# A change to a kernel

A Trainium2 kernel in Tile. Each change is traced through the code before it is run; then its result is given, and at the end why.

## The inputs

From the reference program:

~~~python
D_MODEL = 1024
BATCH = 1
SEQ = 256
DEPTH = 2
DEC_BATCH = 1
DEC_SEQ = 1024
PAST_LEN = 256
GRID_W = 64
N_HEADS = 8
N_KV = 2
HEAD_DIM = 64
GQA_G = N_HEADS // N_KV
ATT_W = N_HEADS * HEAD_DIM
KV_W = N_KV * HEAD_DIM
WINDOW = 128
BLOCK = 128
ROPE_BASE = 10000.0
LRU_W = 512
LRU_BLOCKS = 8
LRU_BD = LRU_W // LRU_BLOCKS
LRU_CONV = 4
LRU_C = 8.0
FNET_GROUPS = 4
FNET_W = 512
FNET_GD = FNET_W // FNET_GROUPS
HY_W = 512
HY_ORDER = 2
HY_CONV = 3
HY_BANDS = 16
HY_EMB = 1 + 2 * HY_BANDS
HY_HID = 64
HY_FILT = 2 * HY_ORDER * HY_W
HY_DECAY_MIN = math.log(100.0) / 1.5
HY_DECAY_MAX = math.log(100.0) / 0.3
EVEN_IN = ATT_W + 2 * KV_W + 2 * LRU_W
EVEN_OUT = ATT_W + LRU_W
ODD_IN = FNET_W + (HY_ORDER + 1) * HY_W
ODD_OUT = FNET_W + HY_W
D_FF = 4 * D_MODEL
N_MOD = 6
N_EVEN = (DEPTH + 1) // 2
N_ODD = DEPTH // 2
EPS = 1e-6
NEG = -1e30
kernel_name = 'hybrid_diffusion_prefix_step'
~~~

The reference program's inputs, by name, type and shape:

~~~text
x_prompt: float32 [1, 256, 1024]
x_sample: float32 [1, 1024, 1024]
c: float32 [1, 1024]
cache_k: float32 [1, 1, 256, 2, 64]
cache_v: float32 [1, 1, 256, 2, 64]
state_lru: float32 [1, 1, 2, 512]
c_ctx: float32 [1024]
mod_w: float32 [2, 1024, 6144]
mod_b: float32 [2, 6144]
norm_mix: float32 [2, 1024]
norm_mlp: float32 [2, 1024]
norm_final: float32 [1024]
mlp_w1: float32 [2, 1024, 4096]
mlp_w2: float32 [2, 4096, 1024]
ev_w_in: float32 [1, 1024, 1792]
ev_w_out: float32 [1, 1024, 1024]
attn_sink: float32 [1, 8]
lru_conv_w: float32 [1, 4, 512]
lru_conv_b: float32 [1, 512]
lru_w_r: float32 [1, 2, 8, 64, 64]
lru_b_r: float32 [1, 2, 512]
lru_w_i: float32 [1, 2, 8, 64, 64]
lru_b_i: float32 [1, 2, 512]
lru_lambda: float32 [1, 2, 512]
od_w_in: float32 [1, 1024, 2048]
od_w_out: float32 [1, 1024, 1024]
hy_conv_w: float32 [1, 3, 1536]
hy_conv_b: float32 [1, 1536]
hy_w1: float32 [1, 33, 64]
hy_b1: float32 [1, 64]
hy_w2: float32 [1, 64, 64]
hy_b2: float32 [1, 64]
hy_w3: float32 [1, 64, 2048]
hy_freq: float32 [1, 2, 64]
hy_log_decay: float32 [1, 2048]
hy_bias: float32 [1, 2, 512]
~~~

## The kernel

This version passes the check below. Parts that the changes do not touch are left out, as marked.

~~~python
import contextlib
import math
import numpy as np
import concourse.bass as bass
from concourse import mybir
F32 = mybir.dt.float32
F32R = mybir.dt.float32r
AF = mybir.ActivationFunctionType
ALU = mybir.AluOpType
AX = mybir.AxisListType
PSUM = bass.MemoryType.PSUM
DRAM = bass.MemoryType.DRAM
D = 1024
LP = 256
LS = 1024
NT = LP + LS
KD = D // 128
CH = [(0, 256, 0), (256, 512, 1), (768, 512, 1)]
HC = [(0, 258), (258, 512), (770, 512)]
HW = 1282
SLOTS = 32
EPS = 1e-6
RC = math.sqrt(0.5)
MAGIC = 12582912.0
TWO_PI = 2.0 * math.pi
C1 = 6.28125
C2 = TWO_PI - C1
FWD = {0: 0, 4: 1, 1: 2, 2: 5, 3: 8}
INV = {0: 11, 4: 13, 1: 15, 2: 18, 3: 21}
NBLK = 24
def _hi(a):
    u = np.ascontiguousarray(a, dtype=np.float32).view(np.uint32).astype(np.uint64)
    u = (u + 0x7FF + ((u >> 12) & 1)) & 0xFFFFF000
    return u.astype(np.uint32).view(np.float32)
def _split(a):
    h = _hi(a.astype(np.float32))
    l = _hi((a - h.astype(np.float64)).astype(np.float32))
    return h, l
# ... lines 39 to 41 left out
    def ph(f0):
        return 2 * np.pi * b[:, None] * (f0 + 8 * f[None, :]) / 2048.0
# ... lines 44 to 73 left out
def _const_arrays():
# ... lines 75 to 79 left out
    for L in (LS, LP):
# ... lines 81 to 85 left out
    for L in (LS, LP):
# ... lines 87 to 91 left out
        zs.append(np.concatenate([tn[:, None], np.cos(a), -np.sin(a)], axis=1).T)
    c["zt"] = np.concatenate([zs[0], zs[1], zs[0][:, ::-1], zs[1][:, ::-1]], axis=1).astype(np.float32)
    tn = np.zeros((128, 2, 10))
    for d in range(2):
        for tt in range(10):
            L, t0 = (LS, tt * 128) if tt < 8 else (LP, (tt - 8) * 128)
            t = t0 + np.arange(128)
            if d:
                t = L - 1 - t
            tn[:, d, tt] = -(t.astype(np.float32) / np.float32(L))
    c["ntn"] = tn.astype(np.float32)
    pos = np.arange(LS)
    row, col = (pos // 64).astype(np.float32), (pos % 64).astype(np.float32)
    inv = (np.float32(10000.0) ** (-np.arange(16, dtype=np.float32) / np.float32(16))).astype(np.float32)
    cs, sn = np.zeros((64, LS)), np.zeros((64, LS))
    for a, pp in enumerate((row, col)):
        ang = (pp[:, None] * inv[None, :]).astype(np.float32).astype(np.float64)
        for hlf in range(2):
            sl = slice(a * 32 + hlf * 16, a * 32 + hlf * 16 + 16)
            cs[sl] = np.cos(ang).T
            sn[sl] = np.sin(ang).T * (1 if hlf else -1)
    c["rope"] = np.stack([np.tile(cs, (2, 1)), np.tile(sn, (2, 1))], axis=1).astype(np.float32)
    j, q = np.meshgrid(np.arange(128), np.arange(128))
# ... lines 115 to 125 left out
def _pack(i):
    def A(x):
        return np.asarray(x)
# ... lines 129 to 138 left out
    def tiles(w):
        K, M = w.shape
        return w.reshape(K // 128, 128, M // 128, 128).transpose(2, 1, 0, 3).reshape(M // 128, 128, K)
# ... lines 142 to 159 left out
    def cht(v):
        return v.reshape(v.shape[:-1] + (v.shape[-1] // 128, 128))
    sm = []
    cw = cht(A(i["lru_conv_w"])[0])
    sm.append(cw.transpose(2, 1, 0).reshape(128, 16))
    sm.append(cht(A(i["lru_conv_b"])[0]).T)
    for n in ("lru_b_r", "lru_b_i", "lru_lambda", "state_lru"):
        sm.append(cht(A(i[n]).reshape(2, 512)).transpose(2, 1, 0).reshape(128, 8))
    o["lrus"] = np.concatenate(sm, axis=1)
    g = np.zeros((4, 128, 2, 2, 128), np.float32)
    for t, n in enumerate(("lru_w_r", "lru_w_i")):
        w = A(i[n])[0]
        for j in range(4):
# ... lines 173 to 177 left out
    o["hys"] = np.concatenate([hw.reshape(128, 36), hb], axis=1)
    o["hw1"] = A(i["hy_w1"])[0]
    w2 = A(i["hy_w2"])[0]
    bd = np.zeros((128, 128), np.float32)
    bd[:64, :64] = w2
    bd[64:, 64:] = w2
    o["hw2"] = bd
    w3 = A(i["hy_w3"])[0]
    o["hw3"] = np.concatenate([w3, w3], axis=0).reshape(128, 2, 2, 512)
    v = np.stack([A(i["hy_b1"])[0], A(i["hy_freq"])[0, 0], A(i["hy_b2"])[0], A(i["hy_freq"])[0, 1]], axis=1)
    o["hv"] = np.concatenate([v, v], axis=0)
    o["hld"] = A(i["hy_log_decay"]).reshape(1, 2, 2, 512)
    o["hbias"] = cht(A(i["hy_bias"])[0]).transpose(2, 0, 1).reshape(128, 8)
    return {k: np.ascontiguousarray(v, dtype=np.float32) for k, v in o.items()}
def f(ap):
    return ap.bitcast(F32)
def build(tc, a, out, dbg=None):
    nc = tc.nc
    V, S, G, T = nc.vector, nc.scalar, nc.gpsimd, nc.tensor
    ld = nc.sync.dma_start
    dbg = dbg or {}
    root = contextlib.ExitStack()
    cp = root.enter_context(tc.tile_pool(name="cp", bufs=1))
    tp = root.enter_context(tc.tile_pool(name="tp", bufs=4))
    wp = root.enter_context(tc.tile_pool(name="wp", bufs=2))
    gp = root.enter_context(tc.tile_pool(name="gp", bufs=SLOTS))
    dp = root.enter_context(tc.tile_pool(name="dp", bufs=1, space=DRAM))
    psum = {}
    def open_banks():
        st = contextlib.ExitStack()
        psum["b"] = st.enter_context(tc.tile_pool(name="pb", bufs=6, space=PSUM))
        psum["t"] = st.enter_context(tc.tile_pool(name="pt", bufs=2, space=PSUM))
        psum["st"] = st
    def slot(name, shape, dt=F32):
        return gp.tile(shape, dt, tag="g", name=name)
    def tmp(name, shape=(128, 512)):
        return tp.tile(list(shape), F32, tag="t", name=name)
    def bank():
        return psum["b"].tile([128, 512], F32, tag="b", name="pb")
    def tbank():
        return psum["t"].tile([128, 512], F32, tag="t", name="pt")
    def const(name, shape):
        t = cp.tile(shape, F32, name="c_" + name)
        ld(t, a[name])
        return t
    ident = const("ident", [128, 128])
    sel = const("sel", [128, 2])
    cc = const("cc", [128, 8, 2])
    mb = const("mb", [128, 2, 48])
    gn = const("gn", [128, 5, 8])
    ones = cp.tile([128, 128], F32, name="ones")
    G.memset(ones, 1.0)
    kscr = dp.tile([2, 5, 2, 128, 1024], F32, name="kscr")
    kscp = dp.tile([2, 2, 2, 128, 512], F32, name="kscp")
    xscr = dp.tile([8, 128, NT], F32, name="xscr")
    cscr = dp.tile([2, 1024], F32, name="cscr")
    qscr = dp.tile([4, 128, NT], F32, name="qscr")
    lscr = dp.tile([2, 2, 128, 1283], F32, name="lscr")
    yscr = dp.tile([8, 128, NT], F32, name="yscr")
    fscr = dp.tile([128, 10, 512], F32, name="fscr")
    x1scr = dp.tile([128, 10, 512], F32, name="x1scr")
    x2scr = dp.tile([4, 128, NT], F32, name="x2scr")
    def sub(eng, o, x, y):
        eng.tensor_tensor(o, x, y, ALU.subtract)
    def split(src, hi, lo, eng=None):
        S.copy(hi, src)
        sub(eng or V, lo, src, f(hi))
    def mm3(ps, seq):
        n = len(seq) * 3
        i = 0
        for (wh, wl), (mh, ml) in seq:
            for w, m in ((wh, mh), (wh, ml), (wl, mh)):
                T.matmul(ps, w, m, start=(i == 0), stop=(i == n - 1))
                i += 1
    st = slot("silu", [128, 8, 32])
    mod = [[cp.tile([128, 8, 2], F32, name=f"mod{l}{i}") for i in range(6)] for l in range(2)]
    macc = cp.tile([128, 6, 2, 8, 2], F32, name="macc")
    sg = cp.tile([128, 8, 2], F32, name="sg")
# ... lines 256 to 265 left out
    def modulation_pe(i):
        mss = []
        for jj in range(2):
            ps = tbank()
            for h in range(2):
                for kk in range(2):
                    w = wp.tile([128, 4, 256], F32, tag="wr", name="mw")
                    ld(w.rearrange("p k c -> p (k c)"), a["mw"][4 * i + 2 * jj + h, kk])
                    for g in range(4):
                        T.matmul(ps[32 * g:32 * g + 32, 256 * h:256 * h + 256], st[:, 4 * kk + g, :], w[:, g, :],
                                 start=(kk == 0), stop=(kk == 1))
            ms = tmp("ms")
            S.copy(ms, ps)
            mss.append(ms)
        p2 = tbank()
        for c in range(8):
            T.matmul(p2[:, 2 * c:2 * c + 2], mss[c // 4][:, 128 * (c % 4):128 * (c % 4) + 128], sel, start=True, stop=True)
        V.tensor_tensor(mod[0][i], p2[:, 0:16].rearrange("p (c s) -> p c s", s=2),
                        mb[:, 0, 8 * i:8 * i + 8].unsqueeze(2).to_broadcast([128, 8, 2]), ALU.add)
    def modulation(l, which):
        for hf in range(2):
            cb = cp.tile([128, 2, 512], F32, tag="cb", name="cb")
            for s_ in range(2):
                ld(cb[:, s_], cscr[s_:s_ + 1, 512 * hf:512 * hf + 512].to_broadcast([128, 512]))
            for i in which:
                for c2 in range(4):
                    w = wp.tile([128, 2, 512], F32, tag="wr", name="mt")
                    ld(w.rearrange("p c k -> p (c k)"), a["mt"][l, i, hf, c2])
                    for c in range(2):
                        j = tmp("mj")
                        for s_ in range(2):
                            V.scalar_tensor_tensor(j if s_ == 0 else w[:, c], w[:, c], 1.0, cb[:, s_], ALU.mult, ALU.mult,
                                                   accum_out=macc[:, i, hf, 2 * c2 + c, s_:s_ + 1])
                    yield
        for i in which:
            m = mod[l][i]
            V.tensor_tensor(m, macc[:, i, 0], macc[:, i, 1], ALU.add)
            V.tensor_tensor(m, m, mb[:, l, 8 * i:8 * i + 8].unsqueeze(2).to_broadcast([128, 8, 2]), ALU.add)
        yield
    def drain(g):
        for _ in g:
            pass
    def pull(g, n=1):
        for _ in range(n):
            next(g, None)
    def mkcoef(name, l, sc, gi):
        t = cp.tile([128, 8, 2], F32, name=name)
        V.tensor_scalar(t, mod[l][sc], 1.0, None, ALU.add)
        V.tensor_tensor(t, t, gn[:, gi].unsqueeze(2).to_broadcast([128, 8, 2]), ALU.mult)
        return t
    def load_tab(cls, inv, where):
        t0 = (INV if inv else FWD)[cls]
        nb = (2 if inv else 1) if cls in (0, 4) else 3
        r = []
        for i in range(nb):
            if where == "g":
                t = slot("tab", [128, 2, 512], F32R)
            else:
                tag = ("wr", "wh", "wl")[i]
                t = wp.tile([128, 2, 512], F32R, tag=tag, name="tab")
            G.dma_start(t, a["dft"][:, t0 + i])
            r.append(t)
        return r
    def sp2(src, name, eng=None):
        hi, lo = slot(name + "h", [128, 2, 512], F32R), slot(name + "l", [128, 2, 512], F32R)
        split(src, hi, lo, eng)
        return hi, lo
    def fwd_mm(ps, cls, tab, Ar, Ai, ri, m):
        seq = []
        for kt in range(2):
            def tb(blk, c0):
                return tab[blk][:, 0, kt * 256 + c0:kt * 256 + c0 + 128], tab[blk][:, 1, kt * 256 + c0:kt * 256 + c0 + 128]
            ar = (Ar[0][:, kt, :], Ar[1][:, kt, :])
            if cls in (0, 4):
                seq.append((tb(0, 128 * ri), ar))
            else:
                ai = (Ai[0][:, kt, :], Ai[1][:, kt, :])
                if ri == 0:
                    seq += [(tb(0, 128 * m), ar), (tb(1, 128 * m), ai)]
                else:
                    seq += [(tb(0, 128 * m), ai), (tb(2, 128 * m), ar)]
        mm3(ps, seq)
    def s4(name):
        return slot(name, [128, 2, 512])
    rcol = cp.tile([128, 2, 2, 4], F32, name="rcol")
    hbias = const("hbias", [128, 8])
    def hidden():
        sm = slot("fsm", [128, 216])
        hw2, hv, ntn, hw1 = sm[:, 0:128], sm[:, 128:132], sm[:, 132:152], sm[0:33, 152:216]
        zt = [slot(f"zt{d}", [33, NT]) for d in range(2)]
        ld(hw1, a["hw1"])
        ld(hv, a["hv"])
        for d in range(2):
            ld(zt[d], a["zt"][:, NT * d:NT * d + NT])
        ld(hw2, a["hw2"])
        ld(ntn, a["ntn"].rearrange("p d t -> p (d t)"))
        hid = None
        for lay in range(2):
            t1 = slot("sa", [128, NT])
            new = slot(f"hid{lay}", [128, NT])
            for c0, n in ((0, 512), (512, 512), (1024, 256)):
                ps = bank()
                if lay == 0:
                    for d in range(2):
                        T.matmul(ps[64 * d:64 * d + 64, 0:n], hw1, zt[d][:, c0:c0 + n], start=True, stop=True)
                else:
                    T.matmul(ps[:, 0:n], hw2, hid[:, c0:c0 + n], start=True, stop=True)
                t = t1[:, c0:c0 + n]
                V.tensor_scalar(t, ps[:, 0:n], hv[:, 2 * lay:2 * lay + 1], hv[:, 2 * lay + 1:2 * lay + 2], ALU.add, ALU.mult)
                k = slot("sn", [128, 2, 512])
                k1, k2 = k[:, 0, 0:n], k[:, 1, 0:n]
                G.tensor_scalar(k2, t, 1.0 / TWO_PI, MAGIC, ALU.mult, ALU.add)
                G.tensor_scalar(k1, k2, MAGIC, -C1, ALU.subtract, ALU.mult)
                G.tensor_scalar(k2, k2, MAGIC, -C2, ALU.subtract, ALU.mult)
                V.tensor_tensor(t, t, k1, ALU.add)
                V.tensor_tensor(t, t, k2, ALU.add)
                G.tensor_scalar(t, t, 3.1415925, -3.1415925, ALU.min, ALU.max)
                S.activation(new[:, c0:c0 + n], t, AF.Sin)
            hid = new
        hst = []
        for d in range(2):
            own, oth = slice(64 * d, 64 * d + 64), slice(64 - 64 * d, 128 - 64 * d)
            t = slot(f"hst{d}", [128, NT], F32R)
            S.copy(t[own], hid[own])
            sub(V, t[oth], hid[own], f(t[own]))
            hst.append(t)
        return hst, ntn
    class Filt:
        pass
    def filt_begin(n):
        o = Filt()
        o.n, o.E, o.O = n, {}, {}
        o.ed = s4("ed")
        ld(o.ed, a["hld"][:, :, n].to_broadcast([128, 2, 512]))
        S.activation(o.ed, o.ed, AF.Exp)
        r = s4("w3r")
        ld(r, a["hw3"][:, :, n])
        o.w3 = sp2(r, "w3")
        return o
    def filt_gen(o, q, hst, ntn):
        e, od = s4("E"), s4("O")
        o.E[q], o.O[q] = e, od
        for b in range(2):
            tt = (2 * q + b + 8) % 10
            w = s4("win")
            for d in range(2):
                S.activation(w[:, d], o.ed[:, d], AF.Exp, scale=ntn[:, 10 * d + tt:10 * d + tt + 1])
                ps = bank()
                for i in range(2):
                    T.matmul(ps, hst[d][:, tt * 128:tt * 128 + 128], o.w3[i][:, d], start=(i == 0), stop=(i == 1))
                V.tensor_tensor(w[:, d], ps, w[:, d], ALU.mult)
            G.tensor_tensor(e[:, b], w[:, 0], w[:, 1], ALU.add)
            (G if b and q % 2 else V).tensor_tensor(od[:, b], w[:, 0], w[:, 1], ALU.subtract)
    def filt_stats(o):
        n = o.n
        ps = tbank()
        for L in (1, 0):
            acc = [None, None]
            for q in ([0] if L else [1, 2, 3, 4]):
                for i, src in enumerate((o.E[q], o.O[q])):
                    sq = s4("fsq")
                    S.activation(sq, src, AF.Square)
                    if acc[i] is None:
                        acc[i] = sq
                    else:
                        (G if i else V).tensor_tensor(acc[i], acc[i], sq, ALU.add)
            for c in range(4):
                for x in range(4):
                    T.matmul(ps[:, 4 * L + c:4 * L + c + 1], acc[x // 2][:, x % 2, 128 * c:128 * c + 128], ones[:, 0:1],
                             start=(x == 0), stop=(x == 3))
        w = tp.tile([128, 4, 8], F32, tag="fv", name="fv", bufs=1)
        v, r, t, bn = [w[:, i] for i in range(4)]
        V.tensor_scalar(v, ps[:, 0:8], 0.5, EPS, ALU.mult, ALU.add)
        S.activation(t, v, AF.Sqrt)
        V.reciprocal(r, t)
        V.tensor_tensor(t, r, r, ALU.mult)
        V.tensor_tensor(t, t, v, ALU.mult)
        V.tensor_scalar(t, t, -0.5, 1.5, ALU.mult, ALU.add)
        V.tensor_tensor(r, r, t, ALU.mult)
        V.tensor_tensor(bn, v, r, ALU.mult)
        V.tensor_tensor(bn.rearrange("p (l c) -> p l c", c=4), bn.rearrange("p (l c) -> p l c", c=4),
                        hbias[:, 4 * n:4 * n + 4].unsqueeze(1).to_broadcast([128, 2, 4]), ALU.mult)
        V.tensor_copy(rcol[:, n, 0], r[:, 0:4])
        V.tensor_scalar(rcol[:, n, 1], r[:, 4:8], 4.0, None, ALU.mult)
        pr = tbank()
        T.transpose(pr[0:8, 0:128], bn, ident)
        br = tmp("brow", (8, 128))
        V.tensor_copy(br, pr[0:8, 0:128])
        row = slot("brow", [1, 1024])
        ld(row, br)
        for L in (1, 0):
            q = 0 if L else 1
            for x in (o.E[q], o.O[q]):
                V.tensor_tensor(x[0:1, 0], x[0:1, 0], row[:, 512 * L:512 * L + 512], ALU.add)
    def filt_out(dst, cls, tab, Ar, Ai, nr):
        for ri in range(2):
            kt = slot("kt", [128, nr, 512])
            for m in range(nr):
                ps = bank()
                fwd_mm(ps, cls, tab, Ar, Ai, ri, m)
                S.copy(kt[:, m, :], ps)
            ld(dst[ri], kt.rearrange("p a b -> p (a b)"))
    def filt_pre(o, odd):
        if not odd:
            x = [o.E[q] for q in range(1, 5)]
            t0, t1 = s4("t0"), s4("t1")
            G.tensor_tensor(t0, x[0], x[2], ALU.add)
            V.tensor_tensor(t1, x[1], x[3], ALU.add)
            V.tensor_tensor(x[0], x[0], x[2], ALU.subtract)
            G.tensor_tensor(x[3], x[3], x[1], ALU.subtract)
            V.tensor_tensor(x[2], t0, t1, ALU.add)
            V.tensor_tensor(t0, t0, t1, ALU.subtract)
            o.inp = {0: (x[2], None), 4: (t0, None), 2: (x[0], x[3])}
        else:
            x = [o.O[q] for q in range(1, 5)]
            t0, t1 = s4("t0"), s4("t1")
            G.tensor_tensor(t0, x[3], x[1], ALU.subtract)
            V.tensor_tensor(t1, x[1], x[3], ALU.add)
            V.scalar_tensor_tensor(x[1], t0, -RC, x[0], ALU.mult, ALU.add)
            V.scalar_tensor_tensor(x[3], t1, -RC, x[2], ALU.mult, ALU.subtract)
            V.scalar_tensor_tensor(t0, t0, RC, x[0], ALU.mult, ALU.add)
            V.scalar_tensor_tensor(t1, t1, -RC, x[2], ALU.mult, ALU.add)
            o.inp = {1: (x[1], x[3]), 3: (t0, t1)}
    def filt_cls(o, cls):
        tab = load_tab(cls, False, "w")
        r, i = o.inp[cls]
        Ar = sp2(r, "ar")
        Ai = sp2(i, "ai", G) if i is not None else None
        nr = 1 if cls in (0, 4) else 2
        filt_out(kscr[o.n, cls, :, :, 0:512 * nr], cls, tab, Ar, Ai, nr)
        if cls in (0, 4):
            Ap = sp2((o.O if cls else o.E)[0], "ap")
            filt_out(kscp[o.n, cls // 4], cls, tab, Ap, None, 1)
    class Norm:
        pass
    def norm_begin(coef, shift):
        s = Norm()
        s.coef, s.shift, s.acc, s.k, s.h = coef, shift, None, 0, []
        return s
    def norm_tile(s, k, x, defer=False):
        sq = slot("nsq", [128, NT])
        S.activation(sq, x, AF.Square)
        if s.acc is None:
            s.acc = sq
        else:
            G.tensor_tensor(s.acc, s.acc, sq, ALU.add)
        s.x = getattr(s, "x", []) + [x]
        if s.coef is not None and not defer:
            norm_h(s, k)
    def norm_h(s, k):
        x = s.x[k]
        hi, lo = slot(f"hh{k}", [128, HW], F32R), slot(f"hl{k}", [128, HW], F32R)
        for si, (c0, d0, n) in enumerate(((0, 0, 256), (256, 258, 1024))):
            S.activation(hi[:, d0:d0 + n], x[:, c0:c0 + n], AF.Copy, scale=s.coef[:, k, si:si + 1])
            V.scalar_tensor_tensor(lo[:, d0:d0 + n], x[:, c0:c0 + n], s.coef[:, k, si:si + 1], f(hi[:, d0:d0 + n]), ALU.mult, ALU.subtract)
        split(s.shift[:, k, :], hi[:, 256:258], lo[:, 256:258])
        s.h.append((hi, lo))
    def norm_end(s):
        ps = tbank()
        for t in range(10):
            T.matmul(ps[:, t:t + 1], s.acc[:, 128 * t:128 * t + 128], ones[:, 0:1], start=True, stop=True)
        w = tp.tile([128, 3, 10], F32, tag="nv", name="nv", bufs=2)
        v, r, q = w[:, 0], w[:, 1], w[:, 2]
        V.tensor_scalar(v, ps[:, 0:10], 1.0 / D, EPS, ALU.mult, ALU.add)
        S.activation(r, v, AF.Sqrt)
        V.reciprocal(r, r)
        V.tensor_tensor(q, r, r, ALU.mult)
        V.tensor_tensor(q, q, v, ALU.mult)
        V.tensor_scalar(q, q, -0.5, 1.5, ALU.mult, ALU.add)
        V.tensor_tensor(r, r, q, ALU.mult)
        R = cp.tile([128, NT], F32, tag="R", name="R")
        for c0, N, _ in CH:
            nt, t0 = N // 128, c0 // 128
            dg = tmp("dg", (128, 4, 128))[:, 0:nt]
            V.tensor_tensor(dg, ident.unsqueeze(1).to_broadcast([128, nt, 128]),
                            r[:, t0:t0 + nt].unsqueeze(2).to_broadcast([128, nt, 128]), ALU.mult)
            p2 = tbank()
            T.matmul(p2[:, 0:N], ones, dg.rearrange("p a b -> p (a b)"), start=True, stop=True)
            S.copy(R[:, c0:c0 + N], p2[:, 0:N])
        return R
    def wload(src, n=1024):
        raw = wp.tile([128, 1024], F32, tag="wr", name="wr")[:, 0:n]
        ld(raw, src)
        hi = wp.tile([128, 1024], F32R, tag="wh", name="wh")[:, 0:n]
        lo = wp.tile([128, 1024], F32R, tag="wl", name="wl")[:, 0:n]
        split(raw, hi, lo)
        return hi, lo
    def proj(w, wofs, wstride, hs, cols, nk=8, order=None):
        ps = [bank() for _ in cols]
        order = order or range(nk)
        for ki, k in enumerate(order):
            sl = slice(wofs + wstride * k, wofs + wstride * k + 128)
            for pi, (wi, hi) in enumerate(((0, 0), (0, 1), (1, 0))):
                for c, (c0, N) in enumerate(cols):
                    T.matmul(ps[c][:, 0:N], w[wi][:, sl], hs[k][hi][:, c0:c0 + N],
                             start=(ki == 0 and pi == 0), stop=(ki == nk - 1 and pi == 2))
        return ps
    NC = [(c0, N) for c0, N, _ in CH]
    def bvec(ps):
        b = tp.tile([128, 2], F32, tag="bv", name="bv", bufs=4)
        S.copy(b, ps[0][:, 256:258])
        return b
    def evac(ps, R, dst, bias=True):
        b = bvec(ps)
        for c, (c0, N, s) in enumerate(CH):
            V.tensor_tensor(dst(c0, N), ps[c][:, 0:N], R[:, c0:c0 + N], ALU.mult)
        S.activation(dst(0, 256), dst(0, 256), AF.Identity, bias=b[:, 0:1])
        S.activation(dst(256, 1024), dst(256, 1024), AF.Identity, bias=b[:, 1:2])
    def update(ps, gate, m, xold, xnew):
        for c, (c0, N, s) in enumerate(CH):
            V.scalar_tensor_tensor(xnew[:, c0:c0 + N], ps[c][:, 0:N], gate[:, m, s:s + 1],
                                   xold[:, c0:c0 + N], ALU.mult, ALU.add)
    def mlp(l, xt, s, filler, nxt):
        R = norm_end(s)
        for fc in range(8):
            us = []
            for q in range(4):
                w = wload(a["w1"][l, 4 * fc + q])
                ps = proj(w, 0, 128, s.h, HC)
                pull(filler, 3 if fc == 0 else 1)
                uh = slot("uh", [128, NT], F32R)
                ul = slot("ul", [128, NT], F32R)
                b = bvec(ps)
                for c, (c0, N, si) in enumerate(CH):
                    t = tmp("ut")[:, 0:N]
                    V.tensor_tensor(t, ps[c][:, 0:N], R[:, c0:c0 + N], ALU.mult)
                    S.activation(t, t, AF.Relu, bias=b[:, si:si + 1])
                    G.tensor_tensor(t, t, t, ALU.mult)
                    split(t, uh[:, c0:c0 + N], ul[:, c0:c0 + N])
                us.append((uh, ul))
            for cpair in range(4):
                w = wload(a["w2"][l, fc, cpair])
                for c2 in range(2):
# ... lines 599 to 601 left out
                    if fc == 7:
                        norm_tile(nxt, m, xt[m])
                pull(filler)
        drain(filler)
    def even_in(s, R, filler):
        hs = s.h
        segs = ((2, 0, 256), (261, 256, 1024))
        W2 = 1286
        ws = cp.tile([128, 52], F32, name="lrus")
        ld(ws, a["lrus"])
        cw = ws[:, 0:16].rearrange("p (j k) -> p j k", k=4)
        cb = ws[:, 16:20]
        br = ws[:, 20:28].rearrange("p (j d) -> p j d", d=2)
        bi = ws[:, 28:36].rearrange("p (j d) -> p j d", d=2)
        lam = ws[:, 36:44]
        h0 = ws[:, 44:52].rearrange("p (j d) -> p j d", d=2)
        sm = cp.tile([128, 6, 8], F32, name="lsm")
        e, sg_, s2, ac, sp, nsp = [sm[:, i] for i in range(6)]
        V.tensor_scalar(ac, lam, -1.0, None, ALU.mult)
        V.tensor_tensor(e, lam, ac, ALU.max)
        S.activation(e, e, AF.Exp, scale=-1.0)
        V.tensor_scalar(sg_, e, 2.0, None, ALU.add)
        V.reciprocal(sg_, sg_)
# ... lines 625 to 640 left out
        lst = cp.tile([128, 2, 4], F32, name="lst")
# ... lines 642 to 644 left out
        FW = slice(2, 1285)
        def T5(n):
            return slot(n, [128, W2])
        def pc(c0):
            return 2 + c0 if c0 == 0 else 5 + c0
        def pads(t):
            for z0, zn in ((0, 2), (258, 3), (1285, 1)):
                G.memset(t[:, z0:z0 + zn], 0.0)
# ... lines 653 to 730 left out
        def roped(t):
            for s0 in (0, 512):
                c0 = 256 + s0
                q = t[:, c0:c0 + 512]
                r1, r2 = tmp("r1"), tmp("r2")
                V.stream_shuffle(r1, q, smask)
                G.tensor_tensor(r1, r1, rope[1][:, s0:s0 + 512], ALU.mult)
                V.tensor_tensor(r2, q, rope[0][:, s0:s0 + 512], ALU.mult)
                G.tensor_tensor(q, r1, r2, ALU.add)
        def qkv(i, dst):
            w = wload(a["evi"][8 + i])
            ps = proj(w, 0, 128, hs, HC)
            evac(ps, R, lambda c0, N: dst[:, c0:c0 + N])
        def step(n, *gens):
            pull(filler, 3)
            for g in gens:
                pull(g, n)
# ... lines 748 to 783 left out
        def lru_tail(banks):
            for j in (2, 3):
                xc, g = T5("xc"), T5("g")
                ld(xc[:, FW], lscr[j - 2, 0])
                ld(g[:, FW], lscr[j - 2, 1])
                yield
                yield from stage_b(j, xc, g, banks)
        return kk, vt, lru_tail
    LAG = 3
    def attention(kk, vt, lru, ps_s, ps_c, ps_t):
# ... lines 794 to 801 left out
        k2, c2 = [], []
# ... lines 803 to 814 left out
        def info(qb):
            t0 = qb * 128
            if qb < 2:
                return t0, 0, 256, False
            return t0, max(256, t0 - 128), min(NT, t0 + 256), True
        def tps():
            return ps_t.tile([128, 512], F32, tag="t", name="tps")
        lru = lru(tps)
        o = [None] * 4
        def prep(p):
            q = slot("q", [128, NT])
            ld(q, qscr[p])
            qs = [slot(f"qs{h}", [128, NT], F32R) for h in range(2)]
            for h in range(2):
                own, oth = slice(64 * h, 64 * h + 64), slice(64 - 64 * h, 128 - 64 * h)
                S.copy(qs[h][own], q[own])
                sub(V, qs[h][oth], q[own], f(qs[h][own]))
            return qs
        def st1(qb, p, qs):
            t0, w0, w1, ctx = info(qb)
            nw = w1 - w0
            tn = tp.tile([128, 16], F32, tag="tn", name="tn", bufs=8)
            mx, negm, ls, rl = tn[:, 0:4], tn[:, 4:6], tn[:, 6:12].rearrange("p (h c) -> p h c", h=2), tn[:, 12:14]
            s = ps_s.tile([128, 2, 512], F32, tag="s", name="s")
# ... lines 839 to 841 left out
            if ctx:
                sc = ps_c.tile([128, 2, 256], F32, tag="c", name="sc")
# ... lines 844 to 924 left out
    def odd_in(s, R):
        hs = s.h
        hys = cp.tile([128, 48], F32, name="hys")
        ld(hys, a["hys"])
        hy2 = cp.tile([128, 8, 2, 4], F32, name="hy2")
# ... lines 930 to 945 left out
                def pc(c0):
                    return 1 + c0 if c0 == 0 else 3 + c0
# ... lines 948 to 959 left out
                def pc(c0):
                    return c0
# ... lines 962 to 983 left out
    def hyena(n, vt):
        xp_, x = vt[0], vt[1:]
        keep, acc = {}, {}
# ... lines 987 to 1006 left out
        def spectrum(cls, Ar, Ai, tab, ksrc):
            nr = 1 if cls in (0, 4) else 2
            P = [slot(nm, [128, nr, 512], F32R) for nm in ("prh", "prl", "pih", "pil")]
# ... lines 1010 to 1021 left out
        def stage_f(cls):
# ... lines 1023 to 1049 left out
            P = spectrum(cls, Ar, Ai, tab, kscr[n, cls])
# ... lines 1051 to 1054 left out
            return P, Pp
        def inv(cls, tab, P, o, emit):
            nr = 1 if cls in (0, 4) else 2
            terms = []
# ... lines 1059 to 1082 left out
        def cpy(d):
            return lambda b, ps: S.copy(d[:, b], ps)
        def pm(plus, minus, src):
            def e(b, ps):
                for o, op in ((minus, ALU.subtract), (plus, ALU.add))[::-1 if minus is src else 1]:
                    V.tensor_tensor(o[:, b], src[:, b], ps, op)
            return e
        def stage_i(cls, P, Pp):
# ... lines 1091 to 1101 left out
            elif cls == 2:
                acc["y2"], acc["y3"] = s4("y2"), s4("y3")
                inv(2, tab, P, 0, pm(acc["A"], acc["y2"], acc["A"]))
                inv(2, tab, P, 1, pm(acc["y3"], acc["B"], acc["B"]))
            elif cls == 1:
                acc["hr"], acc["hi"] = s4("hr"), s4("hi")
                inv(1, tab, P, 0, cpy(acc["hr"]))
                inv(1, tab, P, 1, cpy(acc["hi"]))
            else:
                hr, hi = acc["hr"], acc["hi"]
                r, s = s4("r"), s4("s")
                inv(3, tab, P, 0, pm(hr, r, hr))
                inv(3, tab, P, 1, pm(s, hi, hi))
                G.tensor_tensor(acc["A"], acc["A"], hr, ALU.add)
                G.tensor_tensor(acc["y2"], acc["y2"], hi, ALU.subtract)
                V.tensor_tensor(hr, r, s, ALU.subtract)
                V.tensor_tensor(hi, r, s, ALU.add)
                V.scalar_tensor_tensor(acc["B"], hr, RC, acc["B"], ALU.mult, ALU.add)
                V.scalar_tensor_tensor(acc["y3"], hi, -RC, acc["y3"], ALU.mult, ALU.add)
        seq = (0, 4, 2, 1, 3)
        prev = None
        for cls in seq:
# ... lines 1124 to 1127 left out
        stage_i(*prev)
        return [acc["P"], acc["A"], acc["B"], acc["y2"], acc["y3"]]
    def gate0(Y, vt):
        for q in range(5):
            gx = s4("gx")
            ld(gx, x1scr[:, 2 * q:2 * q + 2, :])
            (V if q % 2 else G).tensor_tensor(vt[q], Y[q], gx, ALU.mult)
    def gate1(Y):
        ys = [(slot(f"hyh{j}", [128, NT], F32R), slot(f"hyl{j}", [128, NT], F32R)) for j in range(4)]
        for q in range(5):
            gx = slot("gx", [128, 4, 256])
            ld(gx, x2scr[:, :, 256 * q:256 * q + 256].rearrange("c p t -> p c t"))
            (V if q % 2 else G).tensor_tensor(gx, Y[q].rearrange("p a (b t) -> p (a b) t", t=256), gx, ALU.mult)
            for ct in range(4):
                split(gx[:, ct, :], ys[ct][0][:, 256 * q:256 * q + 256], ys[ct][1][:, 256 * q:256 * q + 256])
        return ys
    def fnet():
        xq = []
        for q in range(5):
            t = s4("fx")
            ld(t, fscr[:, 2 * q:2 * q + 2, :])
            xq.append(t)
        fe = slot("fe", [128, 2, 512], F32R)
        G.dma_start(fe, a["feat"])
        tabs = {0: load_tab(0, False, "w"), 4: load_tab(4, False, "w"), 2: load_tab(2, True, "g") if False else load_tab(2, False, "g")}
        x = xq[1:]
        t = [s4(f"ft{i}") for i in range(4)]
        G.tensor_tensor(t[0], x[0], x[2], ALU.add)
        V.tensor_tensor(t[1], x[1], x[3], ALU.add)
        V.tensor_tensor(t[2], x[0], x[2], ALU.subtract)
        G.tensor_tensor(t[3], x[3], x[1], ALU.subtract)
        A2, I2 = sp2(t[2], "fA2"), sp2(t[3], "fI2")
        V.tensor_tensor(t[2], t[0], t[1], ALU.add)
        V.tensor_tensor(t[3], t[0], t[1], ALU.subtract)
        G0, G4, GP = sp2(t[2], "fG0"), sp2(t[3], "fG4"), sp2(xq[0], "fGP")
        def fe_w(i):
            return fe[:, 0, 128 * i:128 * i + 128], fe[:, 1, 128 * i:128 * i + 128]
        ys = []
        for ct in range(4):
            cs = slice(128 * ct, 128 * ct + 128)
            def sq(g, tb):
                return [((g[0][:, b, cs], g[1][:, b, cs]), (tb[:, 0, 256 * b:256 * b + 256], tb[:, 1, 256 * b:256 * b + 256])) for b in range(2)]
            pa = bank()
            mm3(pa[:, 0:256], sq(G0, tabs[0][0]))
            mm3(pa[:, 256:512], sq(G4, tabs[4][0]))
            pb_ = bank()
            mm3(pb_[:, 0:256], sq(A2, tabs[2][0]) + sq(I2, tabs[2][1]))
            mm3(pb_[:, 256:512], sq(I2, tabs[2][0]) + sq(A2, tabs[2][2]))
            pc = bank()
            mm3(pc[:, 0:256], sq(GP, tabs[0][0]))
            xh, xl = slot("xfh", [128, 1280], F32R), slot("xfl", [128, 1280], F32R)
            pav = pa.rearrange("p (c r f) -> p r c f", c=2, r=2)
            def ev(o, src, view=lambda z: z):
                S.copy(view(xh[:, o[0]:o[1]]), src)
                sub(V, view(xl[:, o[0]:o[1]]), src, view(f(xh[:, o[0]:o[1]])))
            def v2(z):
                return z.rearrange("p (c f) -> p c f", c=2)
# ... lines 1185 to 1203 left out
            def pm(dst_p, dst_m, uu, vv):
                V.tensor_tensor(dst_p, uu, vv, ALU.add)
                V.tensor_tensor(dst_m, uu, vv, ALU.subtract)
            pm(yS[:, 4:512:4], yS[:, 1020:512:-4], u[:, 1:128], pv[:, 1:128])
            pm(yS[:, 2:514:4], yS[:, 1022:510:-4], u[:, 128:256], pv[:, 128:256])
# ... lines 1209 to 1212 left out
            S.copy(y[:, 0:1], u[:, 512:513])
            S.copy(y[:, 128:129], pq[:, 258:259])
            ys.append(y)
        return ys
    def split_all(src, nm):
        r = []
        for j in range(4):
            h, l = slot(f"{nm}h{j}", [128, NT], F32R), slot(f"{nm}l{j}", [128, NT], F32R)
            split(src[j], h, l, G if j % 2 else V)
            r.append((h, l))
        return r
    def dump(name, ts, cols=None):
        if name in dbg:
            for k, t in enumerate(ts):
                ld(dbg[name][k], t)
    with root:
        open_banks()
        hst, ntn = hidden()
        fl = [filt_begin(0)]
        for q in range(5):
            filt_gen(fl[0], q, hst, ntn)
        for i in (1, 0):
            modulation_pe(i)
        filt_stats(fl[0])
        fl.append(filt_begin(1))
        filt_pre(fl[0], False)
        for c in (0, 4, 2):
            filt_cls(fl[0], c)
        filt_pre(fl[0], True)
        filt_gen(fl[1], 0, hst, ntn)
        filt_cls(fl[0], 1)
        filt_gen(fl[1], 1, hst, ntn)
        filt_gen(fl[1], 2, hst, ntn)
        filt_cls(fl[0], 3)
        filt_gen(fl[1], 3, hst, ntn)
        filt_gen(fl[1], 4, hst, ntn)
        filt_stats(fl[1])
        filt_pre(fl[1], False)
        for c in (0, 4, 2):
            filt_cls(fl[1], c)
        filt_pre(fl[1], True)
        n0 = norm_begin(mkcoef("cf0", 0, 1, 0), mod[0][0])
        for k in range(8):
            x = slot("x0", [128, NT])
            ld(x, a["x"][k])
            norm_tile(n0, k, x)
            if k in (2, 5):
                filt_cls(fl[1], 1 if k == 2 else 3)
        fill = modulation(0, (2,))
        kk, vt, lru = even_in(n0, norm_end(n0), fill)
        drain(fill)
        psum["st"].close()
        with contextlib.ExitStack() as at:
            attention(kk, vt, lru, *[at.enter_context(tc.tile_pool(name=f"pa{i}", bufs=2, space=PSUM)) for i in range(3)])
        open_banks()
        ys = [None] * 8
        for k in (4, 5, 6, 7, 0, 1, 2, 3):
            t = slot("yraw", [128, NT])
            ld(t, yscr[k])
            ys[k] = (slot(f"yh{k}", [128, NT], F32R), slot(f"yl{k}", [128, NT], F32R))
            split(t, *ys[k], G if k % 2 else V)
        dump("ya", [f(t[0]) for t in ys[:4]])
        dump("yl", [f(t[0]) for t in ys[4:]])
        n1 = norm_begin(None, mod[0][3])
        def fill1():
            yield from modulation(0, (4, 3))
            n1.coef = mkcoef("cf1", 0, 4, 2)
        xt = out_proj(a["evo"], ys, 0, lambda m: a["x"][m], n1, [4, 5, 6, 7, 0, 1, 2, 3], fill1())
        dump("xm0", xt)
        n2 = norm_begin(None, None)
        n2.coef, n2.shift = cp.tile([128, 8, 2], F32, name="cf2"), mod[1][0]
        def fill2():
            yield from modulation(0, (5,))
            yield from modulation(1, (1, 0, 2, 4, 3, 5))
            V.tensor_scalar(n2.coef, mod[1][1], 1.0, None, ALU.add)
            V.tensor_tensor(n2.coef, n2.coef, gn[:, 1].unsqueeze(2).to_broadcast([128, 8, 2]), ALU.mult)
# ... lines 1289 to 1293 left out
        Y = hyena(0, vt)
        gate0(Y, vt)
        fy = fnet()
        Y = hyena(1, vt)
# ... lines 1298 to 1307 left out
        R = norm_end(n4)
        for c0, N, _ in CH:
            for k in range(8):
                o = tmp("no")[:, 0:N]
                if k % 3 == 2:
                    S.activation(o, xt[k][:, c0:c0 + N], AF.Copy, scale=gn[:, 4, k:k + 1])
                    G.tensor_tensor(o, o, R[:, c0:c0 + N], ALU.mult)
                else:
# ... lines 1316 to 1318 left out
_OUTS = {
# ... lines 1320 to 1324 left out
def kernel(**inputs):
# ... lines 1326 to 1329 left out
    arrs.update(_const_arrays())
    nc = _bacc.Bacc("TRN2", target_bir_lowering=False, num_devices=1)
    arrays, a, out = {}, {}, {}
    for name, v in arrs.items():
        v = np.ascontiguousarray(v, dtype=np.float32)
        arrays[f"in_{name}_dram"] = v
        a[name] = nc.dram_tensor(f"in_{name}_dram", v.shape, F32, kind="ExternalInput").ap()
    for name, shape in _OUTS.items():
        out[name] = nc.dram_tensor(f"out_{name}_dram", shape, F32, kind="ExternalOutput").ap()
    with _tile.TileContext(nc, schedule_with_timeline_sim=True) as tc:
        build(tc, a, out)
    r = _run(nc, [arrays], core_ids=[0]).results[0]
# ... lines 1342 to 1348 left out
~~~

## The check

Each version is built for the chip and then run in the instruction-level simulator with its race detector on. The run must end, and the outputs must be finite and agree with the reference within bounds. A version can fail by a data race, a semaphore race, a deadlock, NaN or inf, wrong values, a read of memory that it has not written, or a refusal by the build. The simulator fills memory that was never written with NaN and refuses most reads of bytes that still belong to an earlier tile. Tile gives a tile its slot at its first write; tiles of one tag take their slots in the order in which the code first writes them, while other ready work may be reordered; a deadlock over slots is found when the kernel is built.

## Change 1, to the kernel above

~~~diff
--- before.py
+++ after.py
@@ -220,6 +220,14 @@
         t = cp.tile(shape, F32, name="c_" + name)
         ld(t, a[name])
         return t
+    fsm = slot("fsm", [128, 216])
+    zts = [slot(f"zt{d}", [33, NT]) for d in range(2)]
+    ld(fsm[0:33, 152:216], a["hw1"])
+    ld(fsm[:, 128:132], a["hv"])
+    for d in range(2):
+        ld(zts[d], a["zt"][:, NT * d:NT * d + NT])
+    ld(fsm[:, 0:128], a["hw2"])
+    ld(fsm[:, 132:152], a["ntn"].rearrange("p d t -> p (d t)"))
     ident = const("ident", [128, 128])
     sel = const("sel", [128, 2])
     cc = const("cc", [128, 8, 2])
@@ -350,15 +358,8 @@
     rcol = cp.tile([128, 2, 2, 4], F32, name="rcol")
     hbias = const("hbias", [128, 8])
     def hidden():
-        sm = slot("fsm", [128, 216])
-        hw2, hv, ntn, hw1 = sm[:, 0:128], sm[:, 128:132], sm[:, 132:152], sm[0:33, 152:216]
-        zt = [slot(f"zt{d}", [33, NT]) for d in range(2)]
-        ld(hw1, a["hw1"])
-        ld(hv, a["hv"])
-        for d in range(2):
-            ld(zt[d], a["zt"][:, NT * d:NT * d + NT])
-        ld(hw2, a["hw2"])
-        ld(ntn, a["ntn"].rearrange("p d t -> p (d t)"))
+        hw2, hv, ntn, hw1 = fsm[:, 0:128], fsm[:, 128:132], fsm[:, 132:152], fsm[0:33, 152:216]
+        zt = zts
         hid = None
         for lay in range(2):
             t1 = slot("sa", [128, NT])
@@ -372,14 +373,12 @@
                     T.matmul(ps[:, 0:n], hw2, hid[:, c0:c0 + n], start=True, stop=True)
                 t = t1[:, c0:c0 + n]
                 V.tensor_scalar(t, ps[:, 0:n], hv[:, 2 * lay:2 * lay + 1], hv[:, 2 * lay + 1:2 * lay + 2], ALU.add, ALU.mult)
-                k = slot("sn", [128, 2, 512])
-                k1, k2 = k[:, 0, 0:n], k[:, 1, 0:n]
-                G.tensor_scalar(k2, t, 1.0 / TWO_PI, MAGIC, ALU.mult, ALU.add)
-                G.tensor_scalar(k1, k2, MAGIC, -C1, ALU.subtract, ALU.mult)
-                G.tensor_scalar(k2, k2, MAGIC, -C2, ALU.subtract, ALU.mult)
-                V.tensor_tensor(t, t, k1, ALU.add)
-                V.tensor_tensor(t, t, k2, ALU.add)
-                G.tensor_scalar(t, t, 3.1415925, -3.1415925, ALU.min, ALU.max)
+                k = tmp("sn")[:, 0:n]
+                V.tensor_scalar(k, t, 1.0 / TWO_PI, MAGIC, ALU.mult, ALU.add)
+                V.tensor_scalar(k, k, MAGIC, None, ALU.subtract)
+                V.scalar_tensor_tensor(t, k, -C1, t, ALU.mult, ALU.add)
+                V.scalar_tensor_tensor(t, k, -C2, t, ALU.mult, ALU.add)
+                V.tensor_scalar(t, t, 3.1415925, -3.1415925, ALU.min, ALU.max)
                 S.activation(new[:, c0:c0 + n], t, AF.Sin)
             hid = new
         hst = []
@@ -394,7 +393,7 @@
         pass
     def filt_begin(n):
         o = Filt()
-        o.n, o.E, o.O = n, {}, {}
+        o.n, o.E, o.O, o.acc, o.w, o.s = n, {}, {}, [None, None], {}, {}
         o.ed = s4("ed")
         ld(o.ed, a["hld"][:, :, n].to_broadcast([128, 2, 512]))
         S.activation(o.ed, o.ed, AF.Exp)
@@ -402,37 +401,44 @@
         ld(r, a["hw3"][:, :, n])
         o.w3 = sp2(r, "w3")
         return o
-    def filt_gen(o, q, hst, ntn):
+    def filt_w(o, q, ntn):
+        o.w[q] = []
+        for b in range(2):
+            tt = (2 * q + b + 8) % 10
+            for d in range(2):
+                w = tmp("win")
+                S.activation(w, o.ed[:, d], AF.Exp, scale=ntn[:, 10 * d + tt:10 * d + tt + 1])
+                o.w[q].append(w)
+    def filt_m(o, q, hst):
         e, od = s4("E"), s4("O")
         o.E[q], o.O[q] = e, od
+        w = o.w.pop(q)
         for b in range(2):
             tt = (2 * q + b + 8) % 10
-            w = s4("win")
             for d in range(2):
-                S.activation(w[:, d], o.ed[:, d], AF.Exp, scale=ntn[:, 10 * d + tt:10 * d + tt + 1])
                 ps = bank()
                 for i in range(2):
                     T.matmul(ps, hst[d][:, tt * 128:tt * 128 + 128], o.w3[i][:, d], start=(i == 0), stop=(i == 1))
-                V.tensor_tensor(w[:, d], ps, w[:, d], ALU.mult)
-            G.tensor_tensor(e[:, b], w[:, 0], w[:, 1], ALU.add)
-            (G if b and q % 2 else V).tensor_tensor(od[:, b], w[:, 0], w[:, 1], ALU.subtract)
+                V.tensor_tensor(w[2 * b + d], ps, w[2 * b + d], ALU.mult)
+            G.tensor_tensor(e[:, b], w[2 * b], w[2 * b + 1], ALU.add)
+            (V if b and q % 2 else G).tensor_tensor(od[:, b], w[2 * b], w[2 * b + 1], ALU.subtract)
+    def filt_sq(o, q):
+        L = 0 if q else 1
+        for i, src in enumerate((o.E[q], o.O[q])):
+            sq = s4("fsq")
+            S.activation(sq, src, AF.Square)
+            if o.acc[L] is None:
+                o.acc[L] = sq
+            else:
+                (G if i else V).tensor_tensor(o.acc[L], o.acc[L], sq, ALU.add)
     def filt_stats(o):
         n = o.n
         ps = tbank()
         for L in (1, 0):
-            acc = [None, None]
-            for q in ([0] if L else [1, 2, 3, 4]):
-                for i, src in enumerate((o.E[q], o.O[q])):
-                    sq = s4("fsq")
-                    S.activation(sq, src, AF.Square)
-                    if acc[i] is None:
-                        acc[i] = sq
-                    else:
-                        (G if i else V).tensor_tensor(acc[i], acc[i], sq, ALU.add)
+            acc = o.acc[L]
+            V.tensor_tensor(acc[:, 0], acc[:, 0], acc[:, 1], ALU.add)
             for c in range(4):
-                for x in range(4):
-                    T.matmul(ps[:, 4 * L + c:4 * L + c + 1], acc[x // 2][:, x % 2, 128 * c:128 * c + 128], ones[:, 0:1],
-                             start=(x == 0), stop=(x == 3))
+                T.matmul(ps[:, 4 * L + c:4 * L + c + 1], acc[:, 0, 128 * c:128 * c + 128], ones[:, 0:1], start=True, stop=True)
         w = tp.tile([128, 4, 8], F32, tag="fv", name="fv", bufs=1)
         v, r, t, bn = [w[:, i] for i in range(4)]
         V.tensor_scalar(v, ps[:, 0:8], 0.5, EPS, ALU.mult, ALU.add)
@@ -449,7 +455,7 @@
         V.tensor_scalar(rcol[:, n, 1], r[:, 4:8], 4.0, None, ALU.mult)
         pr = tbank()
         T.transpose(pr[0:8, 0:128], bn, ident)
-        br = tmp("brow", (8, 128))
+        br = slot("br", [8, 128])
         V.tensor_copy(br, pr[0:8, 0:128])
         row = slot("brow", [1, 1024])
         ld(row, br)
@@ -486,16 +492,17 @@
             V.scalar_tensor_tensor(t0, t0, RC, x[0], ALU.mult, ALU.add)
             V.scalar_tensor_tensor(t1, t1, -RC, x[2], ALU.mult, ALU.add)
             o.inp = {1: (x[1], x[3]), 3: (t0, t1)}
-    def filt_cls(o, cls):
-        tab = load_tab(cls, False, "w")
-        r, i = o.inp[cls]
-        Ar = sp2(r, "ar")
-        Ai = sp2(i, "ai", G) if i is not None else None
-        nr = 1 if cls in (0, 4) else 2
-        filt_out(kscr[o.n, cls, :, :, 0:512 * nr], cls, tab, Ar, Ai, nr)
-        if cls in (0, 4):
-            Ap = sp2((o.O if cls else o.E)[0], "ap")
-            filt_out(kscp[o.n, cls // 4], cls, tab, Ap, None, 1)
+    def filt_s(o, cls):
+        r, i = o.inp[cls] if cls < 5 else ((o.O if cls == 9 else o.E)[0], None)
+        o.s[cls] = (sp2(r, "ar"), sp2(i, "ai", G) if i is not None else None)
+    def filt_k(o, cls):
+        Ar, Ai = o.s.pop(cls)
+        if cls < 5:
+            o.tab = load_tab(cls, False, "w")
+            nr = 1 if cls in (0, 4) else 2
+            filt_out(kscr[o.n, cls, :, :, 0:512 * nr], cls, o.tab, Ar, Ai, nr)
+        else:
+            filt_out(kscp[o.n, (cls - 5) // 4], cls - 5, o.tab, Ar, None, 1)
     class Norm:
         pass
     def norm_begin(coef, shift):
@@ -1228,36 +1235,71 @@
     with root:
         open_banks()
         hst, ntn = hidden()
-        fl = [filt_begin(0)]
-        for q in range(5):
-            filt_gen(fl[0], q, hst, ntn)
+        def gen(o, ahead):
+            for q in range(5):
+                if q == 0 and not o.w:
+                    filt_w(o, 0, ntn)
+                filt_m(o, q, hst)
+                if q < 4:
+                    filt_w(o, q + 1, ntn)
+                if q:
+                    filt_sq(o, q - 1)
+                yield
+            filt_sq(o, 4)
+            yield
+        fa = filt_begin(0)
+        ga = gen(fa, None)
+        drain(ga)
+        fb = filt_begin(1)
+        gb = gen(fb, None)
         for i in (1, 0):
             modulation_pe(i)
-        filt_stats(fl[0])
-        fl.append(filt_begin(1))
-        filt_pre(fl[0], False)
-        for c in (0, 4, 2):
-            filt_cls(fl[0], c)
-        filt_pre(fl[0], True)
-        filt_gen(fl[1], 0, hst, ntn)
-        filt_cls(fl[0], 1)
-        filt_gen(fl[1], 1, hst, ntn)
-        filt_gen(fl[1], 2, hst, ntn)
-        filt_cls(fl[0], 3)
-        filt_gen(fl[1], 3, hst, ntn)
-        filt_gen(fl[1], 4, hst, ntn)
-        filt_stats(fl[1])
-        filt_pre(fl[1], False)
-        for c in (0, 4, 2):
-            filt_cls(fl[1], c)
-        filt_pre(fl[1], True)
+        pull(gb)
+        filt_stats(fa)
+        pull(gb)
+        filt_pre(fa, False)
+        filt_s(fa, 0)
+        filt_s(fa, 5)
+        filt_k(fa, 0)
+        filt_s(fa, 4)
+        filt_k(fa, 5)
+        filt_s(fa, 9)
+        filt_k(fa, 4)
+        filt_s(fa, 2)
+        filt_k(fa, 9)
+        filt_pre(fa, True)
+        filt_k(fa, 2)
+        filt_s(fa, 1)
+        pull(gb)
+        filt_k(fa, 1)
+        filt_s(fa, 3)
+        pull(gb, 2)
+        filt_k(fa, 3)
+        drain(gb)
+        filt_stats(fb)
+        filt_pre(fb, False)
+        filt_s(fb, 0)
+        filt_s(fb, 5)
+        filt_k(fb, 0)
+        filt_s(fb, 4)
+        filt_k(fb, 5)
+        filt_s(fb, 9)
+        filt_k(fb, 4)
+        filt_s(fb, 2)
+        filt_k(fb, 9)
+        filt_pre(fb, True)
+        filt_k(fb, 2)
+        filt_s(fb, 1)
         n0 = norm_begin(mkcoef("cf0", 0, 1, 0), mod[0][0])
         for k in range(8):
             x = slot("x0", [128, NT])
             ld(x, a["x"][k])
             norm_tile(n0, k, x)
-            if k in (2, 5):
-                filt_cls(fl[1], 1 if k == 2 else 3)
+            if k == 2:
+                filt_k(fb, 1)
+                filt_s(fb, 3)
+            if k == 4:
+                filt_k(fb, 3)
         fill = modulation(0, (2,))
         kk, vt, lru = even_in(n0, norm_end(n0), fill)
         drain(fill)
~~~

### Trace

1. The hunks, in order.
- `build` prologue: `fsm`, `zts[0]`, `zts[1]` (tag "g") are allocated and loaded before the constants.
- `hidden`: it reads those tiles. `k` becomes `tmp("sn")[:, 0:n]` (tag "t", 4 slots), and range reduction moves from G to V.
- `filt_begin`: new fields `acc`, `w`, `s`.
- `filt_gen` splits into `filt_w` (four "t" tiles) and `filt_m`; `filt_sq` takes the squares out of `filt_stats`.
- `filt_stats`: it uses `o.acc[L]`, one V add and one matmul per column. `br` moves to tag "g".
- `filt_cls` splits into `filt_s` and `filt_k`, with codes 5 and 9 for the prefix parts and `o.tab` kept.
- The driver: generator `gen`, filters `fa` and `fb`, new interleaving, second norm insertion at k == 4.

2. Prologue. `slot` is defined above the new lines. Writes: `fsm[0:33, 152:216]` for hw1, `fsm[:, 128:132]` for hv, `fsm[:, 0:128]` for hw2, `fsm[:, 132:152]` for ntn (2 × 10 = 20 columns). `hidden` reads exactly those four ranges, hw1 on 33 partitions. `zts[d]` is [33, 1280], loaded whole. Every byte read has a writer under the same tile. Lines 256 to 265 are left out and run with three more "g" tiles live; at most four printed ones (with `st`) are then held out of 32.

3. Range reduction. Old: k2 = t/2π + MAGIC, k1 = (k2 − MAGIC)·(−C1), then t + k1, then t + (k2 − MAGIC)·(−C2). New: `V.tensor_scalar(k, t, 1.0 / TWO_PI, MAGIC, ALU.mult, ALU.add)`, subtract MAGIC, then `V.scalar_tensor_tensor(t, k, -C1, t, ALU.mult, ALU.add)`, which is k·(−C1) + t, then the same with C2. Does V round differently from G? The Trainium skill's Vector engine page gives fp32 compute internally, and k is stored as fp32 after adding MAGIC, so the round-to-integer survives. The products and sums have the same order. The clamp stays before `AF.Sin`. In place, `t` is input and output at identical addresses, and all operands are SBUF fp32. Widths n = 512, 512, 256 fit the 512-column tile.

4. Does the windows' tag "t" overrun its 4 slots? `filt_w` writes four tiles, w[q] = (b0d0, b0d1, b1d0, b1d1). `filt_m` reads `w[2 * b + d]`, the same order.
- q = 0: `filt_w(0)` fills 4, `filt_m(0)` is the last reader, then `filt_w(1)` takes the 4 again.
- q = 2: `filt_m(2)` pops, then `filt_w(3)`.
- q = 4: `filt_m(4)`, with no further `filt_w`.
While gb is suspended, four windows are held, so any other "t" tile first written there and finished before the next pull would wait for ever. Between pulls run `filt_stats(fa)`, `filt_pre`, `filt_s` and `filt_k`. `filt_stats` formerly used `tmp("brow", ...)`, which would have been the fifth tile. It is now `br = slot("br", [8, 128])`, and its other small tile is tag "fv". The others use `slot`, `wp` and banks. `modulation_pe` does use `tmp("ms")` twice, but it runs after `drain(ga)` and before the first `pull(gb)`, when no window is held. No deadlock here.

5. Window products. `V.tensor_tensor(w[2 * b + d], ps, w[2 * b + d], ALU.mult)` has one PSUM input, on V. The G add and subtract read only SBUF windows, so G never meets PSUM. The engine choice for `od` is inverted; for b = 1, q odd it is V, otherwise G, and both are legal. `tt` = 8, 9 for q = 0, then 0, 1 for q = 1, up to 6, 7 for q = 4, matching `scale=ntn[:, 10 * d + tt...]`.

6. Statistics. `L = 0 if q else 1`: q = 0 feeds acc[1], q = 1..4 feed acc[0], as the old lists did. First trip q = 0: acc[1] = E[0]², then G adds O[0]². Trip q = 3: V adds E², G adds O². Old matmuls summed acc[x // 2][:, x % 2] over four x. The new tile already holds E² + O², and `V.tensor_tensor(acc[:, 0], acc[:, 0], acc[:, 1], ALU.add)` joins the halves. The same sum reaches column 4L + c. Eight columns of one bank each use start=True. Do they erase one another? The Trainium skill's PSUM page says a first matmul clears bits over the bank but not data, and each group here is a single matmul, so finished columns stay.

7. Are the squares taken before the row-0 bias is added? For fa, `drain(ga)` includes `filt_sq(o, 4)` and precedes `filt_stats(fa)`. For fb, the pulls are q = 0, q = 1, q = 2, then two for q = 3 and 4; `drain(gb)` runs the last `filt_sq`. Then comes `filt_stats(fb)`. Neither filter's E or O is modified earlier.

8. Spectra. `filt_s` with cls < 5 takes `o.inp[cls]`; 5 gives E[0], 9 gives O[0]. Old code paired class 0 with E and class 4 with O. `filt_k(5)` writes `kscp[n, 0]` with class 0; 9 writes `kscp[n, 1]` with class 4. Which table does `o.tab` hold? The order is k0, k5, k4, k9, k2: class 0 at k5 and class 4 at k9. Tag "wr" has two slots, and no load comes between a table and its last reader.
`filt_pre(fa, True)` replaces `inp` before `filt_k(fa, 2)`, but `filt_s(fa, 2)` has already split classes 2's inputs into `o.s[2]`. Of the O tiles the odd pass changes O[2] and O[4] only, and O[0] was split at `filt_s(9)`.

9. "g" slots, in code order, limit 32.
- After `hidden`: fsm, st, hst ×2 = 4.
- End of ga: + ed, w3h, w3l + 10 of E/O + 2 accumulators = 19, about 21 with squares in flight.
- `filt_begin(1)` replaces fa's three: 19, 20 with the raw load.
- After `modulation_pe` the printed code has no more use of st. First pull: fsm, hst (3), fb's 3, fa's 12, E0 and O0: 20. `filt_stats(fa)` adds br and row after the last reader of the 2 accumulators: 20, falling to 18.
- Second pull: E1, O1, acc: 21. `filt_pre` adds t0, t1: 23, falling to 21.
- `filt_s(0)`, `filt_s(5)`: 23 held, 24 while splitting; `kt` buffers give about 25.
- Before `filt_k(fa, 2)`: fixed 6, fb 5, O1..O4 with t0, t1 6, splits 4 = 21.
- Through class 1 and 3: fb grows to 10 of E/O plus 2 accumulators, fixed 6, fa at most 2 inputs and 4 splits = 24, plus kt and a square about 27.
The count stays below 32.

10. Norm phase. Entering it: fb's t0, t1 and four class-1 splits = 6. At k = 2: 6 hh/hl, acc 1, so 13, about 15 with x and nsq. `filt_k(fb, 1)` frees 4, `filt_s(fb, 3)` takes 4 and frees 2. At k = 4: 10 + 1 + 4 = 15 before `filt_k(fb, 3)`. This ends before `even_in`, whose entry state is the same as before.

11. Cross-tag waits. In code order each request for "t", "g", "wr" or a bank is met by releases of earlier readers, so the earliest unfinished instruction can always go on. Generic names: `filt_gen`, `filt_cls` and `fl` vanish; no printed line still uses them. The left-out driver lines 1289 to 1293 and 1298 to 1307 cannot be checked for that.

12. Weighing. No fault was found. The riskiest new access is the set of four windows held in tag "t" across a suspended generator; `br = slot("br", [8, 128])`, with `modulation_pe` placed before the first pull, closes it. The "g" peak near 27 leaves room, and the arithmetic is the same up to summation order. The forecast is that the version passes.

Verdict before the run: it passes the check (chance of passing: 90 in 100).

### Result

The version passed the check.

## Why change 1 passed

A near version deadlocked:

~~~text
DeadlockException: Deadlock detected!
Tile tab_1010 (needed by I-1011, InstDMACopy from kernel.py::334) is waiting for a slot of tag 'wh' of pool 'wp' (bufs=2); all of that tag's slots are held by tab_763, tab_872.
Tile tab_1012 (needed by I-1013, InstDMACopy from kernel.py::334) is waiting for a slot of tag 'wl' of pool 'wp' (bufs=2); all of that tag's slots are held by tab_765, tab_874.
Tile cb_2045 (needed by I-2046, InstDMACopy from kernel.py::297) is waiting for a slot of tag 'cb' (without tag= or offset=, a tile's tag is its name) of pool 'cp' (bufs=1); all of that tag's slots are held by cb_1821.
[cut]
~~~

From that version to this one:

~~~diff
--- before.py
+++ after.py
@@ -456,5 +456,5 @@
         pr = tbank()
         T.transpose(pr[0:8, 0:128], bn, ident)
-        br = tmp("brow", (8, 128))
+        br = slot("br", [8, 128])
         V.tensor_copy(br, pr[0:8, 0:128])
         row = slot("brow", [1, 1024])
~~~

The weak place is tag "t", `bufs=4`. After a pull for q < 4, `gen` is suspended with the four windows of `filt_w(o, q + 1, ntn)` held, and `filt_m` reads them only at the next pull. `filt_stats(fa)` runs between the first two pulls of `gb`. `br = slot("br", [8, 128])` puts its small tile in tag "g", where the trace's recount gives about 20 of 32 slots.

In the near version `br = tmp("brow", (8, 128))` asks for a fifth "t" slot. Its first write, `V.tensor_copy(br, pr[0:8, 0:128])`, needs a window released. The next `filt_m` releases windows only once it has written `e` and `od`. Those are "g" tiles coded after `row`, so their first writes come after `ld(row, br)`, which waits for `br`. That closes the cycle.

The printed message shows `tab_1010` and `tab_1012` waiting for tags 'wh' and 'wl', and `cb_2045` waiting for 'cb'. It is cut and never names `br`, so those waits are likely work stalled behind the cycle; only the one-line difference ties them to it. The rule, slots given at first write and in code order within a tag, is the checker's. This deadlock is found at build, so nothing reaches a chip.

The old kernel used the same `tmp`, but its windows were `s4("win")` tiles in tag "g" and were finished inside `filt_gen`.

The trace in hindsight. The forecast was right. Step 4 decided it: it counted four windows held across the suspended generator, called the old `tmp("brow", ...)` "the fifth tile", and placed `modulation_pe` before the first pull. It stated that such a tile waits for ever without drawing the return path through `row` and the "g" order of `e` and `od`.

One sentence of step 4 is too general: a fifth "t" tile waits for ever only if the next `filt_m` cannot run before it, because other ready work may be reordered. Here the "g" order through `row` makes it so. The result settles the doubts about the "g" peak in step 9, the summation order in step 6 and the left-out driver lines in step 11. Step 2 also leaned on left-out lines 256 to 265, and step 9 on no unseen later use of `st`.

To carry over. When a change leaves tiles of a tag live across a suspended generator, count that tag's slots against every tile requested before the generator resumes. For any excess request, check whether the release it needs lies behind it in another tag's first-write order.
